# A change to a kernel

A Trainium2 kernel in raw Bass. Each change is traced through the code before it is run; then its result is given, and at the end why.

## The inputs

From the reference program:

~~~python
D_MODEL = 2048
BATCH = 1
SEQ = 256
DEPTH = 1
GRID_W = 64
WIN_H = 8
WIN_W = 16
Q_BLOCK = 128
HEAD_DIM = 128
NA_WIDTH = D_MODEL // 2
NA_HEADS = NA_WIDTH // HEAD_DIM
SSM_WIDTH = D_MODEL // 4
SSM_CH = 16
SSM_GROUPS = SSM_WIDTH // SSM_CH
SSM_STATE = 64
MEM_WIDTH = D_MODEL // 4
MEM_HEADS = 4
MEM_HEAD_DIM = MEM_WIDTH // MEM_HEADS
N_MEM = 256
MIX_WIDTH = NA_WIDTH + SSM_WIDTH + MEM_WIDTH
IN_WIDTH = 3 * NA_WIDTH + SSM_WIDTH + MEM_WIDTH
D_FF = 4 * D_MODEL
EPS = 1e-6
DT_MIN = 1e-3
DT_MAX = 1e-1
LAM_RE_MAX = -1e-4
_first_inputs = first_inputs
_narrow_inputs = first_inputs
HEAD_DIM_2 = 64
GROUP_HEADS = 8
GROUP_WIDTH = GROUP_HEADS * HEAD_DIM_2
N_GROUPS = 4
MIX_WIDTH_2 = N_GROUPS * GROUP_WIDTH
D_FF_2 = 4 * D_MODEL
NEG_INF = -1e30
BIG = 1e9
MLA_Q_RANK = 384
MLA_KV_RANK = 128
MLA_NOPE = 64
MLA_ROPE = 32
MLA_V = HEAD_DIM_2
ROPE_THETA = 10000.0
NSA_KV_HEADS = 2
NSA_KV_WIDTH = NSA_KV_HEADS * HEAD_DIM_2
NSA_CMP_LEN = 32
NSA_CMP_STRIDE = 16
NSA_TOP_N = 8
def setup_inputs(seed=0):
    out = dict(first_inputs(seed))
    for name, value in second_inputs(seed + 1).items():
        if name != "x":
            out[name + "_2"] = value
    return out
def setup_inputs(seed=0):
    import zlib
    import numpy as np
    out = dict(_drawn_inputs(seed))
    spreads = {}
    factors = {'ssm_lam_re': 64.0,
     'b_glu': 3.181,
     'mla_q_norm_2': 8.0,
     'mla_kv_norm_2': 3.906,
     'fox_b_f_2': 23.344,
     'nsa_cmp_pos_2': 3.379,
     'swa_sinks_2': 8.0,
     'ssm_b_re': 3.49,
     'ssm_b_im': 3.377,
     'ssm_c_re': 3.415,
     'ssm_c_im': 3.537}
    for name, (base, spread) in spreads.items():
        noise = np.random.default_rng([zlib.crc32(name.encode()), seed]).standard_normal(out[name].shape)
        drawn = base * np.exp(spread * noise) if base else spread * noise
        out[name] = __import__('jax').numpy.asarray(drawn.astype(out[name].dtype))
    for name, factor in factors.items():
        out[name] = (out[name] * factor).astype(out[name].dtype)
    return out
~~~

## The kernel

This version passes the check below. Parts that the changes do not touch are left out, as marked.

~~~python
import concourse.bass as bass
from concourse import mybir
from contextlib import ExitStack
import numpy as np
S = 256
P = 128
TT = S // P
D = 2048
KT = D // P
DFF = 4 * D
FT = DFF // P
EPS = 1e-6
NEG = -1e30
GRID_W, WIN_H, WIN_W = 64, 8, 16
RPB_W = 2 * WIN_W - 1
RPB_H = 2 * WIN_H - 1
NA_HEADS, NA_D = 8, 128
# ... lines 18 to 22 left out
HEADS, HD = 8, 64
ROPE = 32
NOPE = 64
CMP_LEN, CMP_STRIDE = 32, 16
NCMP = (S - CMP_LEN) // CMP_STRIDE + 1
BUCKETS, MAX_DIST = 32, 128
# ... lines 29 to 31 left out
SLOT = 2048
HALF = SLOT // 2
SK = SLOT // 512
# ... lines 35 to 63 left out
def constants():
# ... lines 65 to 89 left out
    hot = np.zeros((P, 2 * S), f)
    hot[t5_bucket(dist), j] = 1
# ... lines 92 to 99 left out
    def did(self, ins, *name):
        ins.then_inc(self.sem, 1)
        self.n += 1
        if name:
            self.book[name] = self.n
    def own(self):
        self.eng.wait_ge(self.sem, self.n)
def program(nc, A, out, seen, book):
# ... lines 108 to 112 left out
    with ctx:
        def sem(name):
            return ctx.enter_context(nc.semaphore(name))
# ... lines 116 to 128 left out
        rinv, st = place("rinv", 52120, 4 * S), place("small_stats", 53144, 40)
        ps = ctx.enter_context(nc.psum_tensor("ps", [P, 8, 512], f32))
        t5_dram = nc.dram_tensor("t5_table", (2 * HEADS, P, 2 * S), f32, kind="Internal")
# ... lines 132 to 135 left out
        def R(a, n, w=S):
            return tiles(region, a, n, w)
# ... lines 138 to 140 left out
        q1, k1, v1 = R(0, 8), R(2048, 8), R(4096, 2, 1024)
        qm, km, vm, ut = R(6144, 4), R(7168, 4), R(8192, 2, 512), R(9216, 4)
        mem_sq, mem_f, x_sq = R(0, KT), R(4096, KT), R(14592, KT)
        iota = region[:, 10240:10496]
        bbarT, cd, bd = R(10496, 16, P), R(12544, 64, 32), R(8192, 64, 32)
        bt = [R(1024 * i, 32, 32) for i in range(4)]
        cosb = [R(14592, 4), R(15616, 4)]
        sinb = [R(16640, 4), R(17664, 4)]
        gre, gim, t2b, tmpb, ga, gb, gc = (tiles(scratch, 1024 * i, 4) for i in range(7))
        decay, t1b, turns = mix[:, 0:4], mix[:, 4:8], mix[:, 12:16]
        decay_f = mix_t[:, 0:1024]
        na_bias = R(14592, 8, 512)
        na_mask = scratch[:, 7168:7680]
# ... lines 154 to 160 stand in the diff
        spare = R(4096, KT)
        t5 = R(0, 2 * HEADS, 384)
        prob2, probT2 = prob1, probT1
        hot, t5mask, t5tab = (region[:, 17040 + 512 * i:17552 + 512 * i] for i in range(3))
        sq_, sk_ = R(6144, 4), region[:, 7168:7424]
        small0, kpe = region[:, 7424:7680], region[:, 7680:7936]
        nq, nk, nv = R(7936, 4), R(8960, 4), R(9984, 2, 384)
        fq, fk, fv, mv = R(10752, 4), R(11776, 4), R(12800, 2, 512), tiles(xl_f, 0, 2, 512)
        causal = region[:, 13824:14336]
        valid = region[:, 14336:14336 + TT * NCMP].rearrange("p (t c) -> p t c", c=NCMP)
# ... lines 171 to 181 left out
        q96, k96 = tiles(xn_t, 0, 8), tiles(xn_t, 2048, 8)
        def near(h, keys=slice(0, S)):
            a = t5[:, h]
            n = len(range(S)[keys])
# ... lines 186 to 191 stand in the diff
        esink = st[:, 24:32].rearrange("p (r t) -> p r t", t=2)
        halfpi = st[:, 32:33]
        onec = st[:, 33:34]
        pe_done, act_done, dve_done, pool_done = sem("pe_done"), sem("act_done"), sem("dve_done"), sem("pool_done")
# ... lines 196 to 205 left out
        blk2_loaded, t5_in, t5_out, t5_loaded = sem("blk2_loaded"), sem("t5_in"), sem("t5_out"), sem("t5_loaded")
        out_written = sem("out_written")
        block = ctx.enter_context(nc.Block())
        def at(*name):
            return seen[name] if seen is not None else 1
        def accs(name, k=0):
            a = 2 * ((ACC0[name] + k) % 2)
            return ps[:, a:a + 2, :]
        def acc4(name, k=0):
            return accs(name, k).rearrange("p b (h s) -> p (b h) s", s=S)
        DOWNS = ("wout1", "ff2_1", "wout2", "ff2_2")
        SLOTS = {n: k for n, k, *_ in STREAM}
        HALF_END = {n: sum(SLOTS[x] for x in DOWNS[:i + 1]) for i, n in enumerate(DOWNS)}
        def rows_ps(t):
            return ps[:, 4 * (1 - t):4 * (1 - t) + 4, :].rearrange("p b c -> p (b c)")
        def cols_ps(kt):
            return ps[:, 4 + kt // 2 % 4, S * (kt % 2):S * (kt % 2) + S]
        def unit(qs, ks, bias, scale, v, mix_tile, base, hd, probs, probTs, nkeys=S, sink=None, gate=None,
                 extra=None, first=True, last=True):
            causal_ = isinstance(bias, list)
            return dict(qs=qs, ks=ks, bias=bias, scale=scale, v=v, mix_tile=mix_tile, base=base, hd=hd, probs=probs,
                        probTs=probTs, n=nkeys, sink=sink, gate=gate, extra=extra, first=first, last=last,
                        keys=[P * (t + 1) if causal_ else nkeys for t in range(TT)])
        causal_tiles = [causal[:, S * t:S * t + P * (t + 1)] for t in range(TT)]
        units = []
        for h in range(MEM_HEADS):
            units.append(unit(qm[:, h], km[:, h], None, MEM_D ** -0.5, lambda kt, h=h: vm[:, kt, P * h:P * h + P],
                              12 + h, 0, P, prob1, probT1))
        for h in range(NA_HEADS):
            units.append(unit(q1[:, h], k1[:, h], na_bias[:, h], NA_D ** -0.5, lambda kt, h=h: v1[:, kt, P * h:P * h + P],
                              h, 0, P, prob1, probT1))
        U1 = len(units)
# ... lines 238 to 247 stand in the diff
                    units.append(unit(nq[grp(h), h % 4], kcmp[grp(h), :], cb, HD ** -0.5,
                                      lambda kt, h=h: vcmp[:, 64 * (h // 4):64 * (h // 4) + 64],
                                      8 + h // 2, 64 * (h % 2), HD, prob2, probT2, nkeys=NCMP, gate=3 * h,
                                      first=True, last=False))
                else:
                    units.append(unit(nq[grp(h), h % 4], nk[grp(h), 1 + b], near_tiles(h), HD ** -0.5,
# ... lines 254 to 267 stand in the diff
            n_o += x["last"]
        RANGE = {"1": (0, U1), "2": (U1, len(units))}
        def scores_ps(i, n):
            return ps[:, 4 + i % 2, 0:TT * n]
        def turned_tiles(x):
            c, r = 0, []
            for kt in range(max(1, x["n"] // P)):
                t0 = next(t for t in range(TT) if x["keys"][t] > P * kt)
                r.append((kt, t0, c))
                c += S - P * t0
            return r
        def out_ps(i):
            x = units[i]
            o = o_of[i] % 2
            return ps[x["base"]:x["base"] + x["hd"], (7, 3)[o], 0:S]
        BODY = 8
        FF1_ITERS = DFF // 1024
        WOUT_ITERS, FF2_ITERS = KT // BODY, FT // BODY
# ... lines 286 to 289 left out
        def cut(a, i, off, per, width):
            if isinstance(i, int):
                return a[:, off + i * per:off + i * per + width]
            return a[:, bass.ds(i * per + off, width)]
        @block.sync
        def _(sp):
            state = {"n": 0}
            def load(src, cols=SLOT):
                n = state["n"]
                if n >= RING:
                    if n - RING in SPLIT_OF:
                        sp.wait_ge(split_ready, 2 * (SPLIT_OF[n - RING] + 1))
                    else:
                        sp.wait_ge(pe_done, at("slot", n - RING))
                dst = ring_slot(n)[:, 0:cols]
                if len(src.shape) == 3:
                    dst = dst.rearrange("p (k c) -> p k c", k=src.shape[1])
                sp.dma_start(dst, src).then_inc(slot_loaded[n % RING], 16)
# ... lines 308 to 313 left out
            def up(name, w):
                for j in range(BODY):
                    load(rows(w, 512 * (j // 4), 512, SK * (j % 4)))
                n0, k0 = SLOT0[name], SPLIT0[name]
                with sp.Fori(1, FF1_ITERS) as i:
                    for j in range(BODY):
                        sp.wait_ge(split_ready, i * (2 * BODY) + 2 * (k0 + j - RING + 1))
                        kt0 = SK * (j % 4)
                        src = w[kt0 * P:(kt0 + SK) * P, bass.ds(i * 1024 + 512 * (j // 4), 512)]
                        sp.dma_start(ring_slot(n0 + j).rearrange("p (k c) -> p k c", k=SK),
                                     src.rearrange("(k p) c -> p k c", p=P)).then_inc(slot_loaded[(n0 + j) % RING], 16)
                state["n"] = n0 + BODY * FF1_ITERS
            def down(name, w, iters):
                for j in range(BODY):
                    load(w[P * j:P * j + P, :])
                n0, k0 = SLOT0[name], SPLIT0[name]
                with sp.Fori(1, iters) as i:
                    for j in range(BODY):
                        sp.wait_ge(split_ready, i * (2 * BODY) + 2 * (k0 + j - RING + 1))
                        sp.dma_start(ring_slot(n0 + j), w[bass.ds(i * (BODY * P) + P * j, P), :]).then_inc(slot_loaded[(n0 + j) % RING], 16)
                state["n"] = n0 + BODY * iters
# ... lines 335 to 362 left out
        chunk_rounded, chunk_ready = sem("chunk_rounded"), sem("chunk_ready")
        CHUNK0 = {"ff2_1": 0, "ff2_2": FT // 4}
        GAINS_OF = {"mlp": "mlp_pre"}
        @block.tensor
        def _(pe):
# ... lines 368 to 383 left out
            def wide3(acc, wh, wl, xh_, xl_, first, done, cols=4):
                for c in range(cols):
                    o, h = acc[:, c], wh[:, P * c:P * c + P]
                    nc.tensor.matmul(o, h, xh_, start=(first and c % 2 == 0), stop=False, skip_group_check=True)
# ... lines 388 to 390 left out
            def tall(acc, w, x, kts, kt, n=512):
                for t in range(TT):
                    last = nc.tensor.matmul(acc[:, t, 0:n], x[:, P * t:P * t + P], w, start=(kt == 0), stop=(kt == kts - 1))
                return last
            def tall3(acc, wh, wl, xh_, xl_, first, done, n=512):
                for t in range(TT):
                    r = slice(P * t, P * t + P)
                    nc.tensor.matmul(acc[:, t, 0:n], xh_[:, r], wh, start=first, stop=False)
# ... lines 399 to 401 left out
            def group(name, x, form="wide", width=512, between=()):
                acc_free(name)
                for j in range(KT // SK):
# ... lines 405 to 413 left out
                    for f in between:
                        f(n)
            def group3(name, norm_name, h, l, form="wide", width=512, sk=SK):
                acc_free(name)
                cols = width // P
                for j in range(KT // sk):
                    k = SPLIT_OF[SLOT0[name] + j]
                    for c in range(sk // 4):
                        pe.wait_ge(dve_done, at(norm_name, "out", j * sk // 4 + c))
                    pe.wait_ge(split_ready, 2 * (k + 1))
                    wh, wl = (split_slot(t, k)[:, 0:sk * width].rearrange("p (k c) -> p k c", k=sk) for t in (wh_t, wl_t))
                    for q in range(sk):
                        kt = sk * j + q
                        a = (wh[:, q], wl[:, q], h[:, kt], l[:, kt], kt == 0, kt == KT - 1)
# ... lines 428 to 439 stand in the diff
                        pe.wait_ge(split_ready, i * (2 * BODY) + 2 * (k + 1))
                        wh, wl = (split_slot(t, k).rearrange("p (k c) -> p k c", k=SK) for t in (wh_t, wl_t))
                        for q in range(SK):
                            kt = SK * (j % 4) + q
                            if first and j < 4:
                                pe.wait_ge(dve_done, at(GAINS_OF.get(norm_name, norm_name), "out", kt))
                            last = wide3(acc4(name, g), wh[:, q], wl[:, q], xh[:, kt], xl[:, kt], kt == 0, kt == KT - 1)
                        last.then_inc(split_used, 1)
                body(0, True)
                with pe.Fori(1, FF1_ITERS) as i:
                    body(i)
                state["n"] += BODY * FF1_ITERS
            def down(name, iters, norm_name=None):
                k0, a0 = SPLIT0[name], ACC0[name]
                def body(i, first):
                    for j in range(BODY):
                        k = k0 + j
                        if norm_name is None:
                            kt = j
                            if j % 4 == 0:
                                pe.wait_ge(chunk_ready, i * 2 + (CHUNK0[name] + j // 4 + 1))
                        else:
                            kt = BODY * i + j
                            pe.wait_ge(dve_done, at(norm_name, "out", kt // 4))
                        pe.wait_ge(split_ready, i * (2 * BODY) + 2 * (k + 1))
                        wh, wl = split_slot(wh_t, k), split_slot(wl_t, k)
                        for t in range(TT):
                            if first and j == 0 and t == 1:
                                pe.wait_ge(acc_freed, a0)
                            h, l = (x[:, kt, P * t:P * t + P] for x in (xh, xl))
                            for c in range(4):
                                o, r = ps[:, 4 * (1 - t) + c, :], slice(512 * c, 512 * c + 512)
                                nc.tensor.matmul(o, h, wh[:, r], start=(first and j == 0), stop=False, skip_group_check=True)
                                nc.tensor.matmul(o, h, wl[:, r], start=False, stop=False, skip_group_check=True)
                                last = nc.tensor.matmul(o, l, wh[:, r], start=False, stop=True, skip_group_check=True)
                            if t == 0:
                                last.then_inc(half_done, 1)
                        last.then_inc(split_used, 1)
                body(0, True)
                if norm_name is None:
                    with pe.Fori(1, iters) as i:
                        body(i, False)
                else:
                    for i in range(1, iters):
                        body(i, False)
                state["n"] += BODY * iters
# ... lines 486 to 533 left out
            def attention(which):
                lo, hi = RANGE[which]
# ... lines 536 to 595 left out
            for part, src in enumerate((bt[2], bt[3])):
                src = src.rearrange("p t s -> p (t s)")
                for k in range(8):
                    o = 8 * part + k
                    last = nc.tensor.transpose(ps[:, 4 + o // 4, P * (o % 4):P * (o % 4) + P], src[:, P * k:P * k + P], ident[:, :])
            m.did(last, "bbar_turned")
            first = state["n"]
            due = {first + (7 * i) // 2: i for i in range(CHUNKS)}
# ... lines 604 to 611 left out
            for g in ("q0", "q1", "k0", "k1"):
                group(g, xn, between=[ssm_steps])
            for g in ("v0", "v1"):
                group(g, xn, "tall", between=[ssm_steps])
            group("qm", xn, between=[ssm_steps])
# ... lines 617 to 625 left out
            pe.wait_ge(act_done, at("evac", "qm"))
            pe.wait_ge(dve_done, at("yev", CHUNKS - 1))
            attention("1")
            norm("outn", xo, [(0, 8), (8, 4), (12, 4)])
# ... lines 630 to 645 stand in the diff
                acc_free(name)
                n, w = take()
                w = w.rearrange("p (l c) -> p l c", l=CMP_LEN)
                for g in range(2):
# ... lines 650 to 655 left out
                pe.wait_ge(blk2_loaded, 48)
# ... lines 657 to 663 left out
            for b, name in enumerate(("uqa", "uqb")):
# ... lines 665 to 674 left out
                for c in range(2):
                    last = nc.tensor.matmul(accs(name + "r")[0:96, c], rturn[0:96, :], q96[0:96, 4 * b + 2 * c:4 * b + 2 * c + 2],
# ... lines 677 to 697 left out
            pe.wait_ge(act_done, at("evac", "mv"))
# ... lines 699 to 708 left out
        def _(act):
# ... lines 710 to 727 left out
            def row_sums(name, product):
                for t in range(TT):
# ... lines 730 to 733 left out
                    m.did(nc.scalar.activation(sq_out[:, 2 + t], rows_ps(t)[:, RIGHT], ACT.Square, accum_out=ssq_a[:, t:t + 1]), name, "ssq")
                    m.did(nc.scalar.activation(ytok[:, t, RIGHT], rows_ps(t)[:, RIGHT], ACT.Copy), name, "rows_a")
                act.wait_ge(dve_done, at(name, "rec"))
                m.did(nc.scalar.activation(var, var, ACT.Sqrt), name, "rinv")
            def half_rows(name, product, scale=None):
                if scale is not None:
                    act.wait_ge(half_done, HALF_END[product])
                    m.did(nc.scalar.activation(ytok[:, 0], rows_ps(0), ACT.Copy, scale=scale[:, 0:1]))
                act.wait_ge(split_used, SPLIT0[product] + SLOTS[product])
                m.did(nc.scalar.activation(ytok[:, 1, RIGHT], rows_ps(1)[:, RIGHT], ACT.Copy,
                                           scale=1.0 if scale is None else scale[:, 1:2]), name, "rows_a")
            def round_slot(name, j, i=0, cols=SLOT):
                n, k = SLOT0[name] + j, SPLIT0[name] + j
                act.wait_ge(slot_loaded[n % RING], i * (16 * BODY // RING) + 16 * (n // RING + 1))
                if k >= SPLIT:
                    act.wait_ge(split_used, i * BODY + (k - SPLIT + 1))
                for h in range(2):
                    r = slice(cols // 2 * h, cols // 2 * (h + 1))
                    nc.scalar.activation(split_slot(wh_t, k)[:, r], ring_slot(n)[:, r], ACT.Copy).then_inc(rounded, 1)
            def root(name, groups):
                act.wait_ge(dve_done, at(name, "rec"))
                r = rinv[:, 0:groups * S]
                m.did(nc.scalar.activation(r, r, ACT.Sqrt), name, "rinv")
            def acc_done(name):
# ... lines 758 to 760 left out
                else:
                    act.wait_ge(pe_done, at("acc", name))
            def evac(name, dst, src=None, bias=None):
                acc_done(name)
                src = acc4(name) if src is None else src
                nc.scalar.activation(dst, src, ACT.Copy).then_inc(acc_freed, 1)
                act.wait_ge(acc_freed, ACC0[name] + 1)
                m.own()
                m.did(nc.scalar.activation(st[:, 36:37], onec, ACT.Copy), "evac", name)
            def evac_hidden(name, g, i=0):
                act.wait_ge(split_used, i * BODY + (SPLIT0[name] + 4 * (g + 1)))
# ... lines 772 to 781 stand in the diff
                            evac_hidden(name, -1, i)
                        if j == 4:
                            evac_hidden(name, 0, i)
                body(0, True)
                with act.Fori(1, FF1_ITERS) as i:
                    body(i)
            def chunk(name, q, i=0):
                c = CHUNK0[name] + q
                act.wait_ge(hidden_ready, i * 2 + (c + 1))
                if isinstance(i, int):
                    act.wait_ge(split_used, SPLIT0[name] - 4 + q + 1)
                else:
                    act.wait_ge(split_used, i * BODY + (SPLIT0[name] + 4 * (q - 1)))
# ... lines 795 to 812 stand in the diff
                    x = units[i]
                    n = x["n"]
                    act.wait_ge(dve_done, at("max", i))
                    m.own()
                    r = i % 4
                    if x["sink"] is not None:
                        m.did(nc.scalar.activation(esink[:, r], nmax[:, r], ACT.Exp, bias=gain("sinks", x["sink"])))
                    for t in range(TT):
# ... lines 821 to 823 left out
                def turned(i):
                    x = units[i]
                    act.wait_ge(pe_done, at("turned", i))
                    if i - 2 >= lo:
                        act.wait_ge(pe_done, at("value", i - 2))
# ... lines 829 to 831 left out
                    m.did(nc.scalar.activation(x["probTs"][0:w, i % 2, 0:c], ps[0:w, (6, 2)[i % 2], 0:c], ACT.Copy), "probT", i)
                def outs(i):
                    x = units[i]
                    if not x["last"]:
                        return
                    act.wait_ge(pe_done, at("value", i))
                    m.did(nc.scalar.activation(mix[x["base"]:x["base"] + x["hd"], x["mix_tile"]], out_ps(i), ACT.Copy), "out", o_of[i])
                for i in range(lo, hi + 4):
                    if lo <= i - 3 < hi:
                        turned(i - 3)
                    if i < hi:
                        exps(i)
                    if lo <= i - 4:
                        outs(i - 4)
            act.dma_start(ident[:, :], A["ident"]).then_inc(small_loaded, 16)
            act.dma_start(gains[:, :], A["gains"]).then_inc(small_loaded, 16)
            act.dma_start(mem_f[:, :, :], A["memT"]).then_inc(mem_loaded, 16)
            act.dma_start(xres[:, :, :], A["xT"]).then_inc(x_loaded, 16)
            act.dma_start(rinv[:, S:S + 96], A["ssm_p"]).then_inc(ssm_loaded, 16)
            act.dma_start(bd, A["ssm_b"]).then_inc(ssm_loaded, 16)
            act.dma_start(cd, A["ssm_c"]).then_inc(ssm_loaded, 16)
            act.dma_start(iota, A["iota"]).then_inc(ssm_loaded, 16)
# ... lines 854 to 880 left out
            act.wait_ge(pe_done, at("bbar_turned"))
# ... lines 882 to 895 left out
            for c, (name, dst, src) in enumerate([("q0", q1[:, 0:4], None), ("q1", q1[:, 4:8], None), ("k0", k1[:, 0:4], None), ("k1", k1[:, 4:8], None),
# ... lines 897 to 900 left out
                evac(name, dst, src)
            act.wait_ge(dve_done, at("gelu_in"))
            m.did(nc.scalar.activation(gb, gb, ACT.Tanh, scale=0.7978845608028654), "gelu_tanh")
            act.wait_ge(pe_done, at("acc", "glu"))
# ... lines 905 to 915 left out
            act.wait_ge(pe_done, at("y", CHUNKS - 1))
            act.dma_start(na_mask, A["na_mask"]).then_inc(na_loaded, 16)
            rpb = A["na_rpb"]
            for r in range(S // GRID_W):
                for rk in range(S // GRID_W):
                    src = bass.AP(rpb.tensor, (rk - r + WIN_H - 1) * RPB_W + WIN_W - 1, [[NA_HEADS * RPB_H * RPB_W - 1, GRID_W], [RPB_H * RPB_W, NA_HEADS], [1, GRID_W]])
                    c0 = S * (r // 2) + GRID_W * rk
                    act.dma_start(na_bias[64 * (r % 2):64 * (r % 2) + 64, :, c0:c0 + GRID_W], src).then_inc(na_loaded, 16)
            attention("1")
            m.own()
            act.wait_ge(dve_done, at("ssm_out"))
            act.wait_ge(pe_done, at("value", U1 - 1))
            square("outn", mix, xo)
            round_slot("wout1", 0)
# ... lines 930 to 951 stand in the diff
            round_slot("mla_c", 2)
            round_slot("mla_c", 3)
# ... lines 954 to 964 stand in the diff
                     ("nv", nv, accs("nv")[:, :, 0:384]), ("sq", sq_, None)]
            for c, (name, dst, src) in enumerate(chain):
                for j in range(1, 4):
                    round_slot(name, j, cols=SK * 384 if name == "nv" else SLOT)
                nxt = chain[c + 1][0] if c + 1 < len(chain) else "small"
                round_slot(nxt, 0, cols=SK * 384 if nxt == "nv" else SLOT)
                evac(name, dst, src)
            round_slot("small", 1)
# ... lines 973 to 979 left out
            for b, name in enumerate(("cmpk", "cmpv")):
                act.wait_ge(pe_done, at("acc", name))
                if b:
                    act.wait_ge(pe_done, at("acc", "cmpk2"))
# ... lines 984 to 999 left out
            for b, name in enumerate(("uqa", "uqb")):
                evac(name, q96[0:96, 4 * b:4 * b + 4], acc4(name)[0:96])
                evac(name + "r", k96[0:96, 4 * b:4 * b + 4], acc4(name + "r")[0:96])
            act.wait_ge(dve_done, at("kcp", 1))
            act.wait_ge(pe_done, at("acc", "cmpv"))
            evac("kper", kper[64:96], accs("kper")[64:96, 0, 0:S])
            for b, name in enumerate(("kna", "knb")):
                act.wait_ge(dve_done, at("q96", b))
                evac(name, k96[0:64, 4 * b:4 * b + 4], acc4(name)[0:64])
            evac("mv", mv, accs("mv"))
            act.wait_ge(pe_done, at("gates_turned"))
# ... lines 1011 to 1014 left out
            act.wait_ge(pe_done, at("value", len(units) - 1))
# ... lines 1016 to 1056 left out
        def _(dve):
            m = Marks(dve, dve_done, book)
            V = nc.vector
            def tt(o, a, b, op, *name):
                m.did(V.tensor_tensor(o, a, b, op), *name)
# ... lines 1062 to 1066 left out
            def token_factor(name):
                dve.wait_ge(pe_done, at(name, "sum"))
# ... lines 1069 to 1094 left out
            def row_factors(name, scale=None, scale2=None):
# ... lines 1096 to 1104 left out
                dve.wait_ge(act_done, at(name, "rinv"))
# ... lines 1106 to 1110 left out
            def residual_gained(name, col, then=None):
                for kt in range(KT):
                    dve.wait_ge(pe_done, at(name, "column", kt | 1))
# ... lines 1114 to 1118 left out
            def residual(name, then=None):
                for kt in range(0, KT, 2):
                    dve.wait_ge(pe_done, at(name, "column", kt + 1))
                    r = slice(kt, kt + 2)
                    src = ps[:, 4 + kt // 2 % 4, :].rearrange("p (t s) -> p t s", s=S)
# ... lines 1124 to 1128 left out
                if then is not None:
                    then(KT - 2)
                    then(KT - 1)
            def moments(name, dims, bank=4):
                dve.wait_ge(pe_done, at(name, "sum"))
                m.own()
                for g, d in enumerate(dims):
                    last = V.tensor_scalar(rinv[:, S * g:S * g + S], ps[:, bank + g // 2, S * (g % 2):S * (g % 2) + S],
                                           1.0 / d, EPS, ALU.mult, ALU.add)
                    m.did(last, name, "sumread")
                m.own()
                r = rinv[:, 0:len(dims) * S]
                m.did(V.reciprocal(r, r), name, "rec")
            def low_gained(name, t, after=None):
# ... lines 1143 to 1145 left out
                if t == 7 and after is not None:
                    low(after, 1)
            def low(name, j, i=0, cols=SLOT):
                n, k = SLOT0[name] + j, SPLIT0[name] + j
                for h in range(2):
                    dve.wait_ge(rounded, i * (2 * BODY) + (2 * k + h + 1))
# ... lines 1152 to 1154 left out
            def norm_split(name, src, full, h, l, groups, col=None):
                dve.wait_ge(act_done, at(name, "rinv"))
# ... lines 1157 to 1161 left out
                for c in range(4):
                    for t in range(4 * c, 4 * c + 4):
                        g = [g for g, (a, n) in enumerate(groups) if a <= t < a + n][0]
                        m.did(V.scalar_tensor_tensor(full[:, t], src[:, t], gain(col or name, t), rinv[:, S * g:S * g + S],
                                                     ALU.mult, ALU.mult), name, "full", c)
# ... lines 1167 to 1173 stand in the diff
                    V.tensor_tensor(h, h, h, ALU.mult).then_inc(hidden_ready, 1)
                def body(i, first=False):
                    for j in range(2 if first else 0, BODY):
                        low(name, j, i)
                        if j == 1 and not first:
                            squared(-1, i)
                        if j == 3 and first:
                            fold(norm_name, spare)
                        if j == 5:
# ... lines 1183 to 1188 stand in the diff
                return lambda: squared(1, FF1_ITERS - 1)
            def down(name, pending):
                def chunk(q, i=0):
                    r = slice(4 * (q % 2), 4 * (q % 2) + 4)
                    dve.wait_ge(chunk_rounded, i * 2 + (CHUNK0[name] + q + 1))
                    fl = lambda a: a.rearrange("p t s -> p (t s)")
                    V.tensor_tensor(fl(xl[:, r]), cut(hid_f, i, 1024 * q, 2048, 1024), fl(xh[:, r]).bitcast(f32),
                                    ALU.subtract).then_inc(chunk_ready, 1)
                chunk(0)
                low(name, 0)
                pending()
                chunk(1)
                for j in range(1, BODY):
                    low(name, j)
                with dve.Fori(1, FF2_ITERS) as i:
                    for j in range(BODY):
                        if j % 4 == 0:
                            chunk(j // 4, i)
                        low(name, j, i)
            def scaled(name, src, dst, g, n, a=0, col=None):
                dve.wait_ge(act_done, at(name, "rinv"))
                m.own()
                for t in range(n):
                    m.did(V.scalar_tensor_tensor(dst[:, a + t], src[:, a + t], gain(col or name, a + t), rinv[:, S * g:S * g + S],
# ... lines 1213 to 1215 left out
            def attention(which, between=()):
                lo, hi = RANGE[which]
                def scale(i):
                    x = units[i]
                    n, r = x["n"], i % 4
                    dve.wait_ge(pe_done, at("scores", i))
                    if i - 3 >= lo:
                        dve.wait_ge(pe_done, at("turned", i - 3))
                    if i - 4 >= lo:
                        dve.wait_ge(act_done, at("exp", i - 4))
                    m.own()
                    s = x["probs"][:, i % 3, 0:TT * n]
# ... lines 1228 to 1359 left out
            for i in range(CHUNKS):
# ... lines 1361 to 1363 left out
                dve.wait_ge(pe_done, at("bu", i))
# ... lines 1365 to 1394 left out
                dve.wait_ge(pe_done, at("y", i))
                m.own()
                yp = ps[:, 4, 0:S]
                o = mix[:, 8 + jt]
                if d == 0:
                    m.did(V.scalar_tensor_tensor(o, ut[:, jt], gain("ssm_d", jt), yp, ALU.mult, ALU.add), "yev", i)
                else:
                    tt(o, yp[:, ::-1], o, ALU.add, "yev", i)
# ... lines 1403 to 1406 left out
            ts(ga, ga, 0.044715, 1.0, ALU.mult, ALU.add)
# ... lines 1408 to 1410 left out
            m.did(V.scalar_tensor_tensor(ga, gb, 1.0, y, ALU.add, ALU.mult))
# ... lines 1412 to 1414 left out
            ts(gc[:, :, 0:1], gains[:, GCOL["b_glu"]:GCOL["b_glu"] + 4].unsqueeze(2), 0.5, None, ALU.mult)
            book["half_b",] = m.n
            dve.wait_ge(act_done, at("glu_gate"))
            m.did(V.scalar_tensor_tensor(gb, gb, 1.0, ga, ALU.add, ALU.mult))
# ... lines 1419 to 1422 left out
            def add_mask(i):
                if i == MEM_HEADS - 1:
                    dve.wait_ge(na_loaded, 16 * 17)
                    m.did(V.tensor_tensor(na_bias, na_bias, na_mask.unsqueeze(1).to_broadcast([P, 8, 512]), ALU.add))
# ... lines 1427 to 1431 left out
            norm_split("outn", mix, mix, xh, xl, [(0, 8), (8, 4), (12, 4)], "out")
            for j in range(2, 2 * BODY):
                low("wout1", j)
            low("ff1_1", 0)
# ... lines 1436 to 1442 stand in the diff
            residual_gained("mpost", "mlp_post")
            low("mla_c", 1)
            moments("attn2", [D], 0)
            norm_split("attn2", xres, mix, xh, xl, [(0, KT)])
# ... lines 1447 to 1455 stand in the diff
                    low(name, j, cols=width(name))
                nxt = W2_GROUPS[c + 2] if c + 2 < len(W2_GROUPS) else "small"
                low(nxt, 0, cols=width(nxt))
            low("small", 1)
            for b in range(2):
                dve.wait_ge(act_done, at("evac", "nk"))
                src = nk[:, b]
                win = bass.AP(src.tensor, src.offset, [list(src.ap[0]), [1, CMP_LEN], [CMP_STRIDE, NCMP]])
                tt(kcp[b], win, cpos[:, b].unsqueeze(2).to_broadcast([P, CMP_LEN, NCMP]), ALU.add, "kcp", b)
            dve.wait_ge(act_done, at("small0"))
            m.did(V.scalar_tensor_tensor(fneg, small0, -1.0, small0, ALU.mult, ALU.max), "f_abs")
            for b, name in enumerate(("cmpk", "cmpv")):
# ... lines 1468 to 1470 left out
                ts(ch[:, 2], ch[:, 2], 0.044715, 1.0, ALU.mult, ALU.add)
# ... lines 1472 to 1474 left out
                m.did(V.scalar_tensor_tensor(ch[:, 3], ch[:, 1], 1.0, ch[:, 0], ALU.add, ALU.mult))
# ... lines 1476 to 1480 left out
            dve.wait_ge(act_done, at("mlan", "rinv"))
            m.did(V.scalar_tensor_tensor(mix[:, 3], mix[:, 3], gain("mla_kv"), rinv[:, S:2 * S], ALU.mult, ALU.mult), "mlan", "out")
# ... lines 1483 to 1485 left out
            m.did(V.tensor_tensor_scan(fneg, ones[:, :], fc8, 0.0, ALU.mult, ALU.add))
            m.own()
            ts(fc8, fneg, HD ** 0.5, None, ALU.mult)
            m.own()
            ts(fneg, fc8, -1.0, None, ALU.mult)
            bc = lambda a, r: a[r].unsqueeze(1).to_broadcast([a[r].shape[0], 4, S])
            r96 = slice(0, 96)
            for b, name in enumerate(("uqar", "uqbr")):
                dve.wait_ge(act_done, at("evac", name))
                q = q96[r96, 4 * b:4 * b + 4]
# ... lines 1496 to 1514 left out
            dve.wait_ge(t5_loaded, 16)
# ... lines 1516 to 1584 left out
def kernel(**inputs):
# ... lines 1586 to 1588 left out
    def build(seen, book):
        nc = bacc.Bacc("TRN2", target_bir_lowering=False, num_devices=1)
        A = {k: nc.dram_tensor(f"in_{k}", v.shape, mybir.dt.from_np(v.dtype), kind="ExternalInput").ap() for k, v in data.items()}
# ... lines 1592 to 1600 left out
~~~

## The check

Each version is built for the chip and then run in the instruction-level simulator with its race detector on. The run must end, and the outputs must be finite and agree with the reference within bounds. A version can fail by a data race, a semaphore race, a deadlock, NaN or inf, wrong values, a read of memory that it has not written, or a refusal by the build. The simulator fills memory that was never written with NaN and refuses most reads of bytes that still belong to an earlier tile.

## Change 1, to the kernel above

~~~diff
--- before.py
+++ after.py
@@ -154,7 +154,7 @@
         prob1, probT1 = tiles(scratch, 0, 3, 512), tiles(scratch, 2048, 2, 512)
         ssm = [rinv[:, S + 32 * i:S + 32 * i + 32] for i in range(24)]
         xo, hid_f = R(0, KT), region[:, 0:FT * S]
-        ytok, sq_out = R(0, TT, D), R(4096, 4, D // 2)
+        ytok, sq_out = R(6144, TT, D), R(10240, 4, D // 2)
         diag = rinv[:, S:2 * S].rearrange("p (t q) -> p t q", t=TT)
         ssq, var, phi, phi2, ssq_a = (st[:, 2 * i:2 * i + 2] for i in range(5))
         LEFT, RIGHT = slice(0, D // 2), slice(D // 2, D)
@@ -186,6 +186,7 @@
             return bass.AP(a.tensor, a.offset + P + (keys.start or 0), [list(a.ap[0]), [-P, TT], [keys.step or 1, n]])
         def near_tiles(h):
             return [t5[:, h, P * (TT - 1 - t):P * (TT - 1 - t) + P * (t + 1)] for t in range(TT)]
+        rel = rinv[:, 3 * S:3 * S + 2 * HEADS]
         nmax = st[:, 0:8].rearrange("p (r t) -> p r t", t=2)
         psumr = st[:, 8:16].rearrange("p (r t) -> p r t", t=2)
         pinv = st[:, 16:24].rearrange("p (r t) -> p r t", t=2)
@@ -238,10 +239,15 @@
         half = lambda h: slice(64 * (h % 2), 64 * (h % 2) + 64)
         grp = lambda h: slice(64 * (h // 4), 64 * (h // 4) + 64)
         for h in range(HEADS):
+            units.append(unit(fq[half(h), h // 2], fk[half(h), h // 2], causal_tiles, HD ** -0.5,
+                              lambda kt, h=h: fv[:, kt, 64 * h:64 * h + 64],
+                              4 + h // 2, 64 * (h % 2), HD, prob2, probT2, extra=h))
             units.append(unit(sq_[grp(h), h % 4], sk_[grp(h), :], near_tiles(HEADS + h), HD ** -0.5,
                               lambda kt, h=h: nv[:, kt, 256 + 64 * (h // 4):320 + 64 * (h // 4)],
                               12 + h // 2, 64 * (h % 2), HD, prob2, probT2, sink=h))
-        for h in range(HEADS):
+            units.append(unit(q96[0:96, h], k96[0:96, h], causal_tiles, (NOPE + ROPE) ** -0.5,
+                              lambda kt, h=h: mv[:, kt, 64 * h:64 * h + 64],
+                              h // 2, 64 * (h % 2), HD, prob2, probT2))
             for b in range(3):
                 if b == 0:
                     cb = near(h, slice(CMP_LEN - 1, S, CMP_STRIDE))
@@ -254,14 +260,6 @@
                                       lambda kt, h=h, b=b: nv[:, kt, 128 * (b - 1) + 64 * (h // 4):128 * (b - 1) + 64 * (h // 4) + 64],
                                       8 + h // 2, 64 * (h % 2), HD, prob2, probT2, gate=3 * h + b,
                                       first=False, last=b == 2))
-        for h in range(HEADS):
-            units.append(unit(fq[half(h), h // 2], fk[half(h), h // 2], causal_tiles, HD ** -0.5,
-                              lambda kt, h=h: fv[:, kt, 64 * h:64 * h + 64],
-                              4 + h // 2, 64 * (h % 2), HD, prob2, probT2, extra=h))
-        for h in range(HEADS):
-            units.append(unit(q96[0:96, h], k96[0:96, h], causal_tiles, (NOPE + ROPE) ** -0.5,
-                              lambda kt, h=h: mv[:, kt, 64 * h:64 * h + 64],
-                              h // 2, 64 * (h % 2), HD, prob2, probT2))
         o_of, n_o = [], 0
         for x in units:
             o_of.append(n_o)
@@ -428,12 +426,17 @@
                         last = wide3(acc4(name), *a, cols=cols) if form == "wide" else tall3(accs(name), *a, n=width)
                     last.then_inc(split_used, 1)
                     state["n"] += 1
-            def up(name, norm_name):
+            def t5_product():
+                pe.wait_ge(t5_in, 48)
+                m.did(nc.tensor.matmul(ps[0:2 * HEADS, 6, :], rel[0:BUCKETS, :], hot[0:BUCKETS, :], start=True, stop=True), "t5_table")
+            def up(name, norm_name, between=None):
                 k0, a0 = SPLIT0[name], ACC0[name]
                 def body(i, first=False):
                     for j in range(BODY):
                         if j == 4 and first:
                             token_sum(norm_name, spare)
+                            if between is not None:
+                                between()
                         k, g = k0 + j, j // 4
                         if j % 4 == 0:
                             pe.wait_ge(acc_freed, i * 2 + (a0 + g - 1))
@@ -630,16 +633,12 @@
             pe.wait_ge(dve_done, at("outn", "sumread"))
             down("wout1", WOUT_ITERS, "outn")
             columns("post", diag)
-            up("ff1_1", "mlp")
+            up("ff1_1", "mlp", t5_product)
             down("ff2_1", FF2_ITERS)
             columns("mpost", diag)
             norm("attn2", mix, [(0, KT)], 0)
             for g in W2_GROUPS:
                 group3(g, "attn2", xh, xl, "tall" if g in ("fv", "nv") else "wide", 384 if g == "nv" else 512)
-                if g == "mla_c":
-                    pe.wait_ge(t5_in, 32)
-                    m.did(nc.tensor.matmul(ps[0:2 * HEADS, 6, :], rinv[0:BUCKETS, S:S + 2 * HEADS], hot[0:BUCKETS, :],
-                                           start=True, stop=True), "t5_table")
             group3("small", "attn2", xh, xl, width=256, sk=8)
             for b, name in enumerate(("cmpk", "cmpv")):
                 pe.wait_ge(dve_done, at("kcp", b))
@@ -772,10 +771,20 @@
                 act.wait_ge(small_loaded, 32)
                 nc.scalar.activation(cut(hid_f, i, 1024 * g, 2048, 1024), accs(name, g).rearrange("p b c -> p (b c)"),
                                      ACT.Relu).then_inc(acc_freed, 1)
-            def up(name, norm_name):
+            def t5_write():
+                act.wait_ge(dve_done, at("t5_masked"))
+                act.dma_start(t5_dram.ap(), t5tab[0:2 * HEADS, :].unsqueeze(1).to_broadcast([2 * HEADS, P, 2 * S])).then_inc(t5_out, 16)
+            def t5_read(chunks):
+                act.wait_ge(chunk_ready, chunks)
+                act.wait_ge(t5_out, 16)
+                src = bass.AP(t5_dram.ap().tensor, P - 1, [[2 * S - 1, P], [2 * S * P, 2 * HEADS], [1, 384]])
+                act.dma_start(t5, src).then_inc(t5_loaded, 16)
+            def up(name, norm_name, between=None):
                 def body(i, first=False):
                     for j in range(2 if first else 0, BODY):
                         round_slot(name, j, i)
+                        if first and j == 7 and between is not None:
+                            between()
                         if first and j in (2, 3):
                             square(norm_name, xres, spare, (2 * j - 4, 2 * j - 3))
                         if j == 0 and not first:
@@ -795,18 +804,22 @@
                 act.wait_ge(small_loaded, 32)
                 nc.scalar.activation(xh[:, 4 * (q % 2):4 * (q % 2) + 4].rearrange("p t s -> p (t s)"),
                                      cut(hid_f, i, 1024 * q, 2048, 1024), ACT.Copy).then_inc(chunk_rounded, 1)
-            def down(name, iters, pending=None):
+            def down(name, iters, pending=None, between=None, cut_at=1):
                 chunk(name, 0)
                 round_slot(name, 0)
                 pending()
                 chunk(name, 1)
                 for j in range(1, BODY):
                     round_slot(name, j)
-                with act.Fori(1, iters) as i:
-                    for j in range(BODY):
-                        if j % 4 == 0:
-                            chunk(name, j // 4, i)
-                        round_slot(name, j, i)
+                for lo, hi in ((1, cut_at), (cut_at, iters)):
+                    if lo == cut_at and between is not None:
+                        between()
+                    if lo < hi:
+                        with act.Fori(lo, hi) as i:
+                            for j in range(BODY):
+                                if j % 4 == 0:
+                                    chunk(name, j // 4, i)
+                                round_slot(name, j, i)
             def attention(which):
                 lo, hi = RANGE[which]
                 def exps(i):
@@ -930,22 +943,22 @@
             round_slot("wout1", 1)
             root("outn", 3)
             high("outn", xh)
+            act.dma_start(hot, A["t5"][:, 0:512]).then_inc(t5_in, 16)
+            act.dma_start(rel[0:BUCKETS], A["rel"]).then_inc(t5_in, 16)
+            act.dma_start(t5mask, A["t5"][:, 512:1024]).then_inc(t5_in, 16)
             for j in range(2, 2 * BODY):
                 round_slot("wout1", j)
             round_slot("ff1_1", 0)
             row_sums("post", "wout1")
             high_gained("mlp_pre", "post", "ff1_1")
-            up("ff1_1", "mlp")
-            down("ff2_1", FF2_ITERS, lambda: evac_hidden("ff1_1", 1, FF1_ITERS - 1))
+            up("ff1_1", "mlp", t5_write)
+            down("ff2_1", FF2_ITERS, lambda: evac_hidden("ff1_1", 1, FF1_ITERS - 1), lambda: t5_read(CHUNK0["ff2_1"] + 6), 4)
             round_slot("mla_c", 0)
             row_sums("mpost", "ff2_1")
             round_slot("mla_c", 1)
             square("attn2", xres, mix, ready=added("mpost"))
             root("attn2", 1)
             high("attn2", xh)
-            act.dma_start(hot, A["t5"][:, 0:512]).then_inc(t5_in, 16)
-            act.dma_start(rinv[0:BUCKETS, S:S + 2 * HEADS], A["rel"]).then_inc(t5_in, 16)
-            act.dma_start(t5mask, A["t5"][:, 512:1024]).then_inc(blk2_loaded, 16)
             act.dma_start(region[:, 13824:14976], A["block2"]).then_inc(blk2_loaded, 16)
             act.dma_start(region[:, 16144:16400], A["cmp_w2"]).then_inc(blk2_loaded, 16)
             act.dma_start(region[:, 16976:17040], A["cmp_pos"]).then_inc(blk2_loaded, 16)
@@ -954,11 +967,6 @@
             round_slot("fq", 0)
             act.wait_ge(dve_done, at("attn2", "out", 3))
             evac("mla_c", mix[:, 0:4])
-            act.wait_ge(dve_done, at("t5_masked"))
-            act.dma_start(t5_dram.ap(), t5tab[0:2 * HEADS, :].unsqueeze(1).to_broadcast([2 * HEADS, P, 2 * S])).then_inc(t5_out, 16)
-            act.wait_ge(t5_out, 16)
-            src = bass.AP(t5_dram.ap().tensor, P - 1, [[2 * S - 1, P], [2 * S * P, 2 * HEADS], [1, 384]])
-            act.dma_start(t5, src).then_inc(t5_loaded, 16)
             m.own()
             square("mlan", mix[:, 0:4], mix[:, 4:8])
             chain = [("fq", fq, None), ("fk", fk, None), ("fv", fv, accs("fv")), ("nq", nq, None), ("nk", nk, None),
@@ -1167,7 +1175,11 @@
                     if c:
                         lows(c - 1)
                 lows(3)
-            def up(name, norm_name):
+            def t5_mask():
+                dve.wait_ge(t5_in, 48)
+                dve.wait_ge(pe_done, at("t5_table"))
+                tt(t5tab[0:2 * HEADS, :], ps[0:2 * HEADS, 6, :], t5mask[0:2 * HEADS, :], ALU.add, "t5_masked")
+            def up(name, norm_name, between=None):
                 def squared(g, i):
                     h = cut(hid_f, i, 1024 * g, 2048, 1024)
                     dve.wait_ge(acc_freed, i * 2 + (ACC0[name] + g + 1))
@@ -1183,6 +1195,8 @@
                             if first:
                                 token_factor(norm_name)
                             squared(0, i)
+                            if first and between is not None:
+                                between()
                 body(0, True)
                 with dve.Fori(1, FF1_ITERS) as i:
                     body(i)
@@ -1436,7 +1450,7 @@
             row_sums("post", "wout1")
             row_factors("post")
             residual_gained("post", "post", lambda t: low_gained("mlp_pre", t, "ff1_1"))
-            down("ff2_1", up("ff1_1", "mlp"))
+            down("ff2_1", up("ff1_1", "mlp", t5_mask))
             low("mla_c", 0)
             row_sums("mpost", "ff2_1")
             row_factors("mpost", phi, phi2)
@@ -1447,9 +1461,7 @@
             low("mla_c", 2)
             low("mla_c", 3)
             low("fq", 0)
-            dve.wait_ge(blk2_loaded, 64)
-            dve.wait_ge(pe_done, at("t5_table"))
-            tt(t5tab[0:2 * HEADS, :], ps[0:2 * HEADS, 6, :], t5mask[0:2 * HEADS, :], ALU.add, "t5_masked")
+            dve.wait_ge(blk2_loaded, 48)
             for c, name in enumerate(W2_GROUPS[1:]):
                 width = lambda g: SK * 384 if g == "nv" else SLOT
                 for j in range(1, 4):
~~~

### Trace

1. Hunks in order.
 - `ytok` moves from region 0 to 6144..10240, and `sq_out` from 4096 to 10240..14336.
 - New name `rel`, at rinv columns 768..784.
 - Attention-2 units are interleaved per head: fox, sink, MLA, three NSA.
 - PE gains `t5_product`, called in `up("ff1_1")`; the copy in the W2 loop goes. It uses bank 6 and `t5_in` at 48.
 - ACT gains `t5_write` and `t5_read`, and `down` is cut at 4.
 - The `hot`, `rel` and `t5mask` DMAs move to after the outn root. `t5mask` now counts on `t5_in`.
 - DVE gains `t5_mask`, and the `blk2_loaded` wait falls from 64 to 48.

2. Layout. `t5 = R(0, 2 * HEADS, 384)` is 0..6144. `hid_f` is 64*256 = 16384 columns, `spare` is 4096..8192, and `hot`, `t5mask`, `t5tab` are 17040..18576. So `t5` no longer meets `ytok` or `sq_out`, and the three tables lie above `hid_f`.

3. Does `ytok` now collide with `spare`? They share 6144..8192, which is spare tiles 8..15 and ytok row tile 0. ACT squares into `spare` inside `up`, after `high_gained` and from the updated `xres`. Spare tile 8+m covers ytok columns of kt 2m and 2m+1: m=0 gives kt 0,1; m=4 gives 8,9; m=7 gives 14,15. Since 2m+1 <= 8+m for m up to 7, even a tile-by-tile square follows a residual whose `dve.wait_ge(pe_done, at(name, "column", kt | 1))` puts the needed PE column reads first. The same inequality holds for `residual`, which waits for `kt + 1`. No collision.

4. Do the new `ytok` and `sq_out` meet live `hid_f`? They cover chunks 6..13. For ff2_1 row 0 is read only after the last half, and PE reaches that after `chunk_ready` 16, so all reads of `hid_f` by ACT and DVE are over. For wout1 the older tenants there include qm, km, vm, ut and bbarT; these belong to attention 1 and the SSM, which PE and DVE finish before wout1. The block2 DMA to 13824..14976 overlaps the end of `sq_out`. ACT has by then passed mpost "rec", whose input includes ACT's own sums, and the attn2 "rec". That orders both writers.

5. Early table DMAs. Region 17040 up was `na_bias` (14592..18688). ACT issues after `root("outn", 3)`, which waits on DVE "rec"; DVE's attention-1 reads precede that in its queue, and the Trainium skill's PSUM page states VectorE's queue is strict FIFO. `rel` at 768..784 was `ssm[16]`, dead by then. `root` touches 0..768, and `diag` is 256..512. PE reads `rel[0:BUCKETS]` and `hot[0:BUCKETS]`, 32 partitions each, all written by the DMAs. `t5_in` receives 3*16 = 48, and both waits ask for the full 48.

6. Bank 6 before the product. Post columns used `4 + kt // 2 % 4`, bank 6 last at kt 12,13. PE in j<4 has waited for mlp_pre "out" up to kt 15, which DVE marks after its residual read. ff1_1 accumulators are banks 0..3. The bank of `token_sum`, followed closely by the product, stands in left-out lines; nothing printed puts it in bank 6, and the printed default for sums is 4.

7. Bank 6 after the product. `down("ff2_1")` writes banks 4..7 for t=0, bank 6 at c=2. Is the DVE read ordered before it? ACT waits for `t5_masked` in `t5_write`, later issues the chunk that raises `chunk_rounded`, DVE waits on that and raises `chunk_ready`, and PE waits for `chunk_ready`. Closed by that chain.

8. Deadlock in `up`. ACT stops at j=7 for `t5_masked`, after `round_slot` 7 and after `evac_hidden(name, 0)` at j=4. DVE at j=5 needs that evacuation, the token sum and the product. PE at j=4 needs the DVE fold at j=3 and the DMAs. None needs ACT past j=7. `t5_write` and the mask run only in the unrolled first trip, so marks stay single.

9. `t5_read(CHUNK0["ff2_1"] + 6)` waits for 6. FF2_ITERS = 8, and `cut_at` 4 runs i=1..3, then the read, then i=4..7. By the cut ACT has issued chunks 0..7. Count 6 means chunks 0..5, columns 0..6144, exactly `t5`. Each counted DVE read followed its `chunk_rounded`, so ACT's reads are complete too. DVE's chunk 5 needs nothing ACT issues after the cut. Then `t5_out` 16 orders the DRAM write before the read. Default `cut_at=1` gives an empty first range and (1, iters): unchanged.

10. After landing, what touches 0..6144 before attention 2? `xo` and `spare` return later only; mpost uses the moved buffers. DVE still waits for `t5_loaded` 16. `blk2_loaded` now has three DMAs, 48; the printed PE wait was already 48, now the full total.

11. Unit order. Six units per head, 48 in all; the NSA triple stays adjacent. Outputs of head 0: o=0 bank 7, 1 bank 3, 2 bank 7, 3 bank 3 for three units, then 4 bank 7. Alternation holds, and each output keeps its own mix tile half.

12. Can unit 0, now fox, run before its inputs? The wait for evac "mv" precedes the PE attention. ACT issues that after evac "knb", which waits for `q96` 1, and the scan into `fneg` and `fc8` comes earlier on DVE. MLA at index 2 also needs `q96`, `k96` and `mv`; DVE makes the rope parts before its attention, and score bank 4 recurs at i=2, which needs unit 0's scores read by DVE; that PE wait line is left out. NSA gates now matter at index 3; ACT's gate work stands before its attention, in left-out lines.

13. Weighing. Every printed new access closes. The riskiest is the `t5` DMA into `hid_f` during the down loop, closed by `act.wait_ge(chunk_ready, chunks)` with 6. The remaining doubt lies in hidden waits for the reordered units and in the token-sum bank. The forecast is a pass.

Verdict before the run: it passes the check (chance of passing: 82 in 100).

### Result

The version passed the check. It also gave the right result on a Trainium2 chip.

## Why change 1 passed

A near version failed with a data race:

~~~text
RaceCondition: Single-core race (core 0)
READ(region_60) without proper synchronization with prior op WRITE(region_60) that updates blk2_loaded to 48, but this READ only waited on blk2_loaded >= 0. The prior op is SDMA packets on HWDGE queue of Activation (qActDynamicHW) engines 0,1,2,3,4,5,6,7,8,9,10,11,12,13,14,15 (#32 on engine 0).
Prior Instruction I-8645 : ACT DMACopy out=[dt.float32@region_60_set+16976:[[18784, 128], [1, 64]]] in=[dt.float32@in_cmp_pos_set:[[64, 128], [1, 64]]] queue=qActDynamicHW mode=Copy oob_is_err=True cce_op=AluOpType.bypass single_packet=False ant_dge_precooked=True  update:S[blk2_loaded]+=16
[cut]
~~~

From that version to this one:

~~~diff
--- before.py
+++ after.py
@@ -1462,4 +1462,5 @@
             low("mla_c", 3)
             low("fq", 0)
+            dve.wait_ge(blk2_loaded, 48)
             for c, name in enumerate(W2_GROUPS[1:]):
                 width = lambda g: SK * 384 if g == "nv" else SLOT
~~~

The easiest place to break was the DVE line `dve.wait_ge(blk2_loaded, 64)`. It stood beside the table add that this change moves into `up`, so it looked like part of that block. It also protected a read that stays: `cpos[:, b]` in the `kcp` add, whose bytes come, by its name and its size of 2 * 32 = 64 columns (its definition is left out), from `act.dma_start(region[:, 16976:17040], A["cmp_pos"])`.

This version keeps `dve.wait_ge(blk2_loaded, 48)` before the W2 loop, and the `kcp` add follows it on the same engine. The count is right. `t5mask` now increments `t5_in`, so `blk2_loaded` gets three DMAs of 16. A wait for 64 could no longer be met by the printed increments (not run).

The near version lacked exactly that wait. Its message names the write, the `cmp_pos` DMA at `region_60_set+16976` that brings `blk2_loaded` to 48, and a read that waited for 0. The reader is not named; it is likely the DVE `kcp` add, since `cmp_pos` data feeds `cpos`.

The rule, from the Trainium skill's DMA page and enforced by the message: only the full completion count says that the data has landed. The wait for `evac` "nk" orders the other operand of the add, and nothing printed shows it ordering this DMA.

The trace in hindsight. The forecast was right, but step 10 closed the deciding place only in part. It counted three DMAs and 48, then named only the PE wait; the DVE read of `cpos` that needs the kept wait was never traced. Step 13 named the `t5` DMA as riskiest instead.

Step 11 is false in "o=0 bank 7, 1 bank 3". Attention 1 has 4 + 8 = 12 outputs, so head 0 of attention 2 takes o = 12 to 15; the parity and banks are unchanged. Step 12's "i=2" is likewise unit 14.

Step 6 rested on left-out lines for the `token_sum` bank, and step 12 for the PE score wait and the gates. The pass shows no conflict there in the simulator; the chip result was also right.

To carry over. When a block that held a semaphore wait moves away, list every later read on that engine that relied on the wait, and recount the semaphore if a DMA moved to another one.
